# A change to a kernel

A Trainium2 kernel in raw Bass. Each change is traced through the code before it is run; then its result is given, and at the end why.

## The inputs

From the reference program:

~~~python
D_MODEL = 1024
BATCH = 1
SEQ = 1024
DEPTH = 2
DEC_BATCH = 1
DEC_SEQ = 64
PAST_LEN = 256
CHUNK = 64
QBLOCK = 128
ROPE_THETA = 500000.0
EPS = 1e-6
HEAD_DIM = 64
ROT_DIM = HEAD_DIM // 4
A_HEADS = 8
A_KV_HEADS = 2
IDX_HEADS = 8
IDX_DIM = 32
IDX_ROT = IDX_DIM // 4
TOPK_MAX = 256
B_HEADS = 8
Q_RANK = 256
KV_RANK = 128
B_NOPE = 64
B_ROPE = 32
B_VDIM = 64
C_HEADS = 8
D_HEADS = 8
D_FF = 2816
CONV_W = 3
N_EVEN = (DEPTH + 1) // 2
N_ODD = DEPTH // 2
EVEN_SPLIT = [A_HEADS * HEAD_DIM, A_KV_HEADS * HEAD_DIM, A_KV_HEADS * HEAD_DIM,
              IDX_HEADS * IDX_DIM, IDX_DIM, IDX_HEADS, Q_RANK, KV_RANK, B_ROPE]
ODD_SPLIT = [C_HEADS * HEAD_DIM] * 3 + [C_HEADS] + [D_HEADS * HEAD_DIM] * 3
EVEN_IN = sum(EVEN_SPLIT)
ODD_IN = sum(ODD_SPLIT)
EVEN_MIX = A_HEADS * HEAD_DIM + B_HEADS * B_VDIM
ODD_MIX = (C_HEADS + D_HEADS) * HEAD_DIM
kernel_name = 'hybrid_dsa_mla_fox_stickbreak_convffn_step'
~~~

The reference program's inputs, by name, type and shape:

~~~text
x_prompt: float32 [1, 1024, 1024]
x_sample: float32 [1, 64, 1024]
cache_a_k: float32 [1, 1, 256, 2, 64]
cache_a_v: float32 [1, 1, 256, 2, 64]
cache_a_idx_k: float32 [1, 1, 256, 32]
cache_b_latent: float32 [1, 1, 256, 128]
cache_b_rope: float32 [1, 1, 256, 32]
cache_c_k: float32 [1, 1, 256, 8, 64]
cache_c_v: float32 [1, 1, 256, 8, 64]
cache_c_logf: float32 [1, 1, 256, 8]
cache_d_k: float32 [1, 1, 256, 8, 64]
cache_d_v: float32 [1, 1, 256, 8, 64]
state_ffn_conv: float32 [2, 1, 2, 2816]
g_mix: float32 [2, 1024]
g_ffn: float32 [2, 1024]
g_final: float32 [1024]
w_in_even: float32 [1, 1024, 1480]
g_b_q: float32 [1, 256]
g_b_kv: float32 [1, 128]
w_b_uq: float32 [1, 256, 768]
w_b_ukv: float32 [1, 128, 1024]
w_o_even: float32 [1, 1024, 1024]
w_in_odd: float32 [1, 1024, 3080]
b_forget: float32 [1, 8]
w_o_odd: float32 [1, 1024, 1024]
w_up: float32 [2, 1024, 5632]
w_conv: float32 [2, 3, 2816]
b_conv: float32 [2, 2816]
w_down: float32 [2, 2816, 1024]
~~~

## The kernel

This version passes the check below. Parts that the changes do not touch are left out, as marked.

~~~python
import math
from contextlib import ExitStack
import concourse.bass as bass
from concourse import mybir
F32 = mybir.dt.float32
F32R = mybir.dt.float32r
BF16 = mybir.dt.bfloat16
ALU = mybir.AluOpType
ACT = mybir.ActivationFunctionType
AX_X = mybir.AxisListType.X
ds = bass.ds
P = 128
D = 1024
KD = D // P
SEQ, DEC, PAST = 1024, 64, 256
# ... lines 16 to 22 left out
A_IN, C_IN, D_IN = 1480, 1544, 1536
TOPK_P, TOPK_S = 256, 80
QR, KVR = 256, 128
FF = 2816
NF = FF // P
# ... lines 28 to 31 left out
FROM = 1
class Phase:
    free = []
    last = []
    def __init__(self, nc, name, reset_by="pool"):
        self.nc, self.name, self.ctx, self.sems, self.reset_by = nc, name, ExitStack(), [], reset_by
# ... lines 38 to 41 left out
        Phase.last = self.sems
        return self.ctx.__exit__(*a)
    def sb(self, name, shape, dt=F32):
        return self.ctx.enter_context(self.nc.sbuf_tensor(f"{self.name}_{name}", shape, dt))
    def twin(self, name, shape):
        return twin(self.nc, self.ctx, f"{self.name}_{name}", shape)
    def ps(self, name, shape=(P, 512), dt=F32):
        return self.ctx.enter_context(self.nc.psum_tensor(f"{self.name}_{name}", list(shape), dt))
    def sem(self, name):
        self.sems.append(Phase.free.pop(0))
        return self.sems[-1]
# ... lines 53 to 76 left out
        Phase.last = []
        return self.ctx.enter_context(self.nc.Block())
    @staticmethod
    def provide(nc, ctx):
        Phase.free = [ctx.enter_context(nc.semaphore(f"stage_sem{j}")) for j in range(SEMAPHORES)]
        shared = {x: ctx.enter_context(nc.semaphore(x)) for x in SHARED}
        Phase.unset, Phase.last = Phase.free + list(shared.values()), []
# ... lines 84 to 115 left out
    def __init__(self, ph, nc, consts, x, g_dram):
        self.nc, self.x = nc, x
        self.ident = consts["ident"]
        self.g_dram = g_dram
        self.junk = ph.sb("junk", [P, D], BF16)
        self.hn = ph.sb("hn", [P, D])
        self.gT = ph.sb("gT", [P, KD])
        self.eps = consts["eps"]
        self.stat = ph.sb("stat", [P, 3])
        self.tp = [ph.ps("ht0"), ph.ps("ht1")]
        self.g_in = ph.sem("g_in")
        self.ssq = ph.sem("ssq")
        self.rt = ph.sem("rt")
        self.rinv = ph.sem("rinv")
        self.hn_ready = ph.sem("hn_ready")
        self.ht_ready = ph.sem("ht_ready")
        self.hf_ready = ph.sem("hf_ready")
        self.hi_ready = ph.sem("hi_ready")
        self.lo_ready = ph.sem("lo_ready")
# ... lines 135 to 162 left out
    def dve_scale_g(self, dve, i, lo, n=P):
# ... lines 164 to 177 left out
def three_passes(nc, out, lhs, rhs, first, last, on_top=False):
    (lh, ll), (rh, rl) = lhs, rhs
    nc.tensor.matmul(out, lh, rh, start=first, stop=False, skip_group_check=on_top)
    nc.tensor.matmul(out, lh, rl, start=False, stop=False, skip_group_check=on_top)
    return nc.tensor.matmul(out, ll, rh, start=False, stop=last, skip_group_check=on_top)
# ... lines 183 to 185 left out
FAR = KD - 1
def twin(nc, ctx, name, shape, side="left"):
    raw = ctx.enter_context(nc.sbuf_tensor(name, shape, F32, side=side))
    at = nc.sbuf_top if side == "right" else nc.sbuf_base - 4 * math.prod(shape[1:])
    return raw, nc.alloc_sbuf_tensor_at(f"{name}_r", shape, F32R, offset=at)
class Ahead:
    def __init__(self, shared, name, w_dram, homes, low, late=(), pairs=False, x=None):
        self.w_dram, self.homes, self.low, self.late, self.pairs, self.x = w_dram, homes, low, late, pairs, x
        self.soon = [k for k in range(FAR) if k not in late]
        self.order = self.soon + list(late) + [FAR]
        self.soon_in, self.late_in, self.x_in = (shared[f"{name}_{x}"]
                                        for x in ("soon_in", "late_in", "x_in"))
# ... lines 198 to 201 left out
    def fetch(self, sp, k, home, sem):
        for p, r in self.rows_of(k):
            sp.dma_start(home[p], self.w_dram[r]).then_inc(sem, 16)
# ... lines 205 to 217 left out
def projection(nc, dram, consts, kind, x_src, g_dram, w_dram, dst, out, pre=None):
# ... lines 219 to 226 left out
        sb, sem = ph.sb, ph.sem
        whi = sb("whi", [P, KD, width], F32R)
        wraw, wlo = ph.twin("wlo", [P, KD if pre is None else KD - FAR, width])
        raw_of, low_of = [[w[:, k, :] for k in range(KD if pre is None else KD - FAR)] for w in (wraw, wlo)]
# ... lines 231 to 250 left out
        w_hi, w_lo = sem("w_hi"), sem("w_lo")
# ... lines 252 to 286 left out
        block = ph.block()
        @block.sync
        def _(sp):
            def load_w():
                if pre is not None:
                    pre.fetch(sp, FAR, raw_of[FAR], w_in[0])
                    return
                for g in range(ng):
                    if g == 1:
                        load_cache()
                        load(1)
                    for k in range(KD):
                        c = slice(go[g], go[g] + gw[g])
                        sp.dma_start(raw_of[k][:, c], w_dram[k * P:(k + 1) * P, c]).then_inc(w_in[2 * g + k // 4], 16)
# ... lines 301 to 404 left out
            def high(i, slot):
                if not is_first(i):
                    act.wait_ge(mm_ready, FROM + ng * (i - 1))
                norm.act_hi(act, i, high_of(i, slot), rest_of(i, slot))
# ... lines 409 to 516 left out
            def low(i, slot):
                norm.dve_lo(dve, i, high_of(i, slot), rest_of(i, slot), low_part(i, slot))
# ... lines 519 to 693 left out
TILES = NT + 1
# ... lines 695 to 705 left out
    def __init__(self, order):
        self.order = order
# ... lines 708 to 722 left out
    at, done = {}, 0
    for i in range(len(ALL)):
        n = (2 if i in TWICE else 1) if i <= SEARCH_ENDS else 0
        at[i] = list(range(done, done + n))
# ... lines 727 to 735 left out
        self.of = []
        self.copied_by, self.place = [], []
# ... lines 738 to 756 left out
        return max(j for j, what in self.of[i] if what[0] == "t") + 1
    def copied(self, i, by):
        return max((self.place[j] for j, what in self.of[i] if what[0] == "t" and self.copied_by[j] == by), default=0)
def attention(nc, dram, consts, kind, src, home, fetch=None, soon=None):
# ... lines 761 to 774 left out
        sb, sem = ph.sb, ph.sem
# ... lines 776 to 782 left out
            up = sb("up", [P, n_top], mybir.dt.int32)
# ... lines 784 to 817 left out
        block = ph.block()
# ... lines 819 to 1282 left out
            "spare": sb("top_spare", [P, n])}
# ... lines 1284 to 1289 left out
        sb, sem = ph.sb, ph.sem
# ... lines 1291 to 1295 left out
        block = ph.block()
        qiT, kiT, wi, bias, at, top = (src[x] for x in ("qiT", "kiT", "wi", "bias", "bias_at", "top"))
# ... lines 1298 to 1361 left out
GROUPS = 3 * 32 + 8
# ... lines 1363 to 1366 left out
        sb, sem = ph.sb, ph.sem
# ... lines 1368 to 1373 left out
        high = sb("high", [GROUPS, KEYS], F32R)
        fk, fq = sb("fk", [GROUPS, KEYS], F32R), sb("fq", [GROUPS, TILES * P], F32R)
        place = sb("place", [GROUPS, 4, P], F32R)
# ... lines 1377 to 1379 left out
        filled, grouped, tp_ready, summed, high_done = (sem("filled"), sem("grouped"), sem("tp_ready"), sem("summed"),
                                                        sem("high_done"))
# ... lines 1382 to 1396 left out
        block = ph.block()
# ... lines 1398 to 1497 left out
RING = 4
HALF, QUARTER = TOK // 2, TOK // 4
# ... lines 1500 to 1515 left out
def act_high(nc, act, raw, high, sums, hi, before, batches=range(3)):
# ... lines 1517 to 1521 left out
def dve_low(nc, dve, low, high, sums, hi, lo, j, batches=range(3)):
# ... lines 1523 to 1530 left out
        sb, sem = ph.sb, ph.sem
        whi = sb("whi", [P, KD, D], F32R)
        wraw, wown = ph.twin("wown", [P, D])
        raw_of, low_of = pre.homes + [wraw[:]], pre.low + [wown[:]]
# ... lines 1535 to 1542 left out
        w_in, w_hi, w_lo = sem("w_in"), sem("w_hi"), sem("w_lo")
        tap_in, tap_tp, tap_out = sem("tap_in"), sem("tap_tp"), sem("tap_out")
        half_added = sem("half_added")
        a_hi, a_lo, mm_ready, added = sem("a_hi"), sem("a_lo"), sem("mm_ready"), sem("added")
        up_sums, up_hi, up_lo, folded = sem("up_sums"), sem("up_hi"), sem("up_lo"), sem("folded")
        low, high = nxt["low"], nxt["high"]
        block = ph.block()
# ... lines 1550 to 1553 left out
            def load_x(i):
                if is_last(i):
                    sp.dma_start(xb[i % RING][0:DEC, :], x_src[1]).then_inc(x_in[i % 2], 16)
                else:
                    sp.dma_start(xb[i % RING][:], x_src[0][i * P:(i + 1) * P]).then_inc(x_in[i % 2], 16)
# ... lines 1559 to 1716 left out
def quarter(s, half):
    return half * HALF + s * QUARTER
def gate_columns(t0):
# ... lines 1720 to 1731 stand in the diff
        cv = sb("cv", [P, TOK])
# ... lines 1733 to 1739 stand in the diff
        up_ready, taken, added = sem("up_ready"), sem("taken"), sem("added")
        started, seam, tails = sem("started"), sem("seam"), sem("tails")
        c0_done, c1_done, c2_done, silu_done, a_done = sem("c0"), sem("c1"), sem("c2"), sem("silu"), sem("a_done")
        block = ph.block()
# ... lines 1744 to 1752 left out
        def ready(m, what, s):
            return FROM + 14 * m + 2 * PRODUCTS.index(what) + s + 1
        def taken_of(m, what, s):
            return FROM + 8 * m + 2 * ("c11", "c12", "c22", "c21").index(what) + s + 1
        def added_of(m, what, s):
            return FROM + 6 * m + 2 * ("c11", "c22", "c12").index(what) + s + 1
# ... lines 1759 to 1761 left out
        def _(sp):
            def store(m):
                sp.wait_ge(a_done, FROM + m + 1)
                sp.dma_start(dram["a"][m], U[m % 3][:]).then_inc(a_out[m % 3], 16)
                if m % 2 and m < NF - 2:
                    for j in range(4):
                        sp.wait_ge(pair_summed, FROM + 4 * (m // 2) + j + 1)
                        sp.dma_start(dram["s"][m // 2, j], sums_of[j % 2][:]).then_inc(s_out[j % 2], 16)
            for m in range(1, NF):
                if m >= 2:
                    sp.wait_ge(up_ready, ready(m - 2, "p4", 1))
# ... lines 1773 to 1780 stand in the diff
            t0, t1 = sums_of[0][:], sums_of[1][:]
            for i in range(NG - 1):
# ... lines 1783 to 1790 left out
                pool.wait_ge(s_out[0], FROM + 32 * i + 16)
                pool.wait_ge(pair_summed, FROM + 4 * i + 2)
                g.tensor_tensor(t0, a12, t1, ALU.subtract).then_inc(pair_summed, 1)
# ... lines 1794 to 1799 stand in the diff
            def copy(m, what):
                for s in range(2):
                    of = {"c11": "p1", "c12": "p6", "c22": "p5", "c21": "p4"}[what]
# ... lines 1803 to 1841 left out
            copy(0, "c12")
            high_of("p3")
            copy(0, "c22")
# ... lines 1845 to 1858 stand in the diff
        @block.vector
        def _(dve):
# ... lines 1861 to 1898 left out
            def low_of(what):
                for s in range(2):
                    dve.wait_ge(t_hi, FROM + 2 * PRODUCTS.index(what) + s + 1)
                    v.tensor_tensor(spot(what, s, 1), spot(what, s, 0), moving_high(what, s).bitcast(F32),
                                    ALU.subtract).then_inc(t_lo, 1)
# ... lines 1904 to 1919 left out
            low_of("p4")
            sum_weights(1)
# ... lines 1922 to 1927 stand in the diff
                set_seam(m)
                add(m, "c11")
# ... lines 1930 to 1937 stand in the diff
            keep_tail(NF - 1)
            gated(NF - 1)
        @block.tensor
        def _(pe):
            for m in range(NF):
                for what in PRODUCTS:
                    if m and what in ("p1", "p6", "p7"):
                        pe.wait_ge(lo, FROM + 3 * prepared(m) + ("p1", "p6", "p7").index(what) + 1)
                    for s in range(2):
# ... lines 1947 to 1958 left out
                        for k in range(4):
                            last = three_passes(nc, bank[:, 0:QUARTER], (high[m % 2][:, j, k, :], low[m % 2][1][:, j, k, :]),
# ... lines 1961 to 1969 stand in the diff
def conv_down(nc, dram, consts, layer, first, out, x_next, fetch, spare):
    wdn = dram["w_down"][layer]
# ... lines 1972 to 1991 stand in the diff
        s_in, x_in, plain_in = sem("s_in"), [sem(f"x_in{j}") for j in range(5)], [sem(f"plain_in{j}") for j in range(4)]
        a_hi, a_lo, w_hi, w_lo, w_lo_pool = sem("a_hi"), sem("a_lo"), sem("w_hi"), sem("w_lo"), sem("w_lo_pool")
        s_hi, s_lo, summed = sem("s_hi"), sem("s_lo"), sem("summed")
        plain_hi, plain_lo = sem("plain_hi"), sem("plain_lo")
        ready, added = sem("ready"), sem("added")
        row_ready, row_added, half_added = sem("row_ready"), sem("row_added"), sem("half_added")
        sample_sum, sample_low, sample_out = sem("sample_sum"), sem("sample_low"), sem("sample_out")
# ... lines 1999 to 2004 left out
        block = ph.block()
        rows = [0, NT] + list(range(1, NT))
        def ready_of(i, what, t=0):
            before = 0
            for x in WORK_ORDER:
# ... lines 2010 to 2016 stand in the diff
                if x == what:
                    break
# ... lines 2019 to 2037 stand in the diff
        def sums_stored(sp, pairs):
            for r in range(2):
                sp.wait_ge(s_out[r], FROM + 32 * pairs)
# ... lines 2041 to 2066 stand in the diff
                a = dram["a"][4 * i:4 * i + tiles].rearrange("c p n -> p c n")
                sp.dma_start(sraw[:, 0:tiles], a[:, :, SEQ:TOK]).then_inc(s_in, 16)
            def load_x(j, t0, n0):
                x = dram["att"][t0 * P:(t0 + 4) * P].rearrange("(t p) n -> p t n", p=P)
                sp.dma_start(xres[:, t0:t0 + 4, n0:n0 + 512], x[:, :, n0:n0 + 512]).then_inc(x_in[j], 16)
            def load_plain(j):
# ... lines 2073 to 2091 stand in the diff
            load_x(2, 4, 512)
            load_a(0, "p3")
# ... lines 2094 to 2101 left out
            for i in range(1, CHUNKS):
# ... lines 2103 to 2109 left out
                for what in ("p5", "p3", "p4"):
                    load_a(i, what)
# ... lines 2112 to 2121 stand in the diff
            load_sample(CHUNKS, 2)
# ... lines 2123 to 2128 stand in the diff
                sp.wait_ge(row_added, FROM + 2)
                sp.dma_start(fetch.x[:], xres[:, 0, :]).then_inc(fetch.x_in, 16)
# ... lines 2131 to 2146 left out
        def _(act):
            s_ = nc.scalar
            def high_w(i, what):
# ... lines 2150 to 2180 stand in the diff
                    act.wait_ge(row_added, FROM + 2 * pos + 2)
                    s_.activation(junk[0:n, :], xres[0:n, t, :], ACT.Square, scale=D ** -0.5,
                                  accum_out=stat[0:n, 0, t:t + 1]).then_inc(ssq, 1)
                    act.wait_ge(ssq, FROM + pos + 1)
                    s_.activation(stat[0:n, 1, t:t + 1], stat[0:n, 0, t:t + 1], ACT.Sqrt,
                                  bias=consts["eps"][0:n]).then_inc(rt, 1)
# ... lines 2187 to 2244 stand in the diff
                    v.tensor_tensor(xs, bank[:, 2 * h:2 * h + 2, :], xs, ALU.add).then_inc(added, 1)
# ... lines 2246 to 2254 left out
            def final(pos, t):
# ... lines 2256 to 2259 left out
                if pos >= 2:
# ... lines 2261 to 2271 stand in the diff
                low(i, "p5")
# ... lines 2273 to 2296 left out
            for pos, t in enumerate(rows):
# ... lines 2298 to 2309 left out
                if pos == 0:
                    xs = xres[0:DEC, NT].rearrange("p (g n) -> p g n", g=2)
                    dve.wait_ge(x_in[4], FROM + 16)
                    dve.wait_ge(sample_sum, FROM + 2)
# ... lines 2314 to 2320 stand in the diff
                        dve.wait_ge(g_in, FROM + 16)
                    final(pos - 1, rows[pos - 1])
            if last_layer:
                final(NT, rows[NT])
# ... lines 2325 to 2339 stand in the diff
                        pe.wait_ge(added, added_of(i - 1, "p4", h))
                    if what == "p2" and i:
                        pe.wait_ge(added, added_of(i - 1, "sz"))
                    if what == "p2" and i == 0 and t == NB - 1:
                        pe.wait_ge(tail_out, FROM + 1)
                    if what == "p5":
                        pe.wait_ge(added, added_of(i, "sy" if t else "sx"))
                    if what in ("p6", "p7", "p3", "p4"):
                        pe.wait_ge(added, added_of(i, {"p6": "p1", "p7": "p6", "p3": "p5", "p4": "p7"}[what], h))
# ... lines 2349 to 2355 stand in the diff
                terms = {"sx": [("p1", 0)], "sy": [("p2", 1)], "sz": [("p5", 0), ("p3", 1)]}[what]
# ... lines 2357 to 2363 left out
                last.then_inc(ready, 1)
            nc.tensor.transpose(Y[0:4 * NF, 3 * 512:3 * 512 + P], tail[:].rearrange("p j c -> p (j c)"), consts["ident"][:]).then_inc(tail_tp, 1)
            for i in range(CHUNKS):
# ... lines 2367 to 2373 stand in the diff
            for pos, t in enumerate(rows):
                for g in range(2):
                    j = 2 * pos + g
                    bank = (X if j % 8 >= 4 else Y)[:, (j % 4) * 512:(j % 4 + 1) * 512]
                    if j < 4:
                        pe.wait_ge(added, added_of(CHUNKS - 1, "sz"))
                    elif j < 8:
                        pe.wait_ge(added, added_of(CHUNKS - 1, "p4", (j - 4) // 2))
# ... lines 2382 to 2393 stand in the diff
        shared = Phase.provide(nc, ctx)
        def sb(name, shape, dt=F32):
            return ctx.enter_context(nc.sbuf_tensor(name, shape, dt))
# ... lines 2397 to 2400 left out
        def tensor(stack, name, shape, dt=F32, side="left"):
            return stack.enter_context(nc.sbuf_tensor(name, shape, dt, side=side))
        def homes(stack, name, width):
            return [[w[:, k, :] for k in range(FAR)] for w in twin(nc, stack, name, [P, FAR, width], side="right")]
# ... lines 2405 to 2411 stand in the diff
        dram["a"] = nc.dram_tensor("scratch_a", (NF, P, TOK), F32, kind="Internal").ap()
        dram["s"] = nc.dram_tensor("scratch_s", (NG - 1, 4, P, 512), F32, kind="Internal").ap()
        x0 = (dram["x_prompt"][0], dram["x_sample"][0])
        x1 = (dram["x1"][0:SEQ], dram["x1"][SEQ:TOK])
        far, wo, ff, up = ExitStack(), ExitStack(), ExitStack(), ExitStack()
# ... lines 2417 to 2447 left out
        soon = twin(nc, far, "wc_soon", [P, FAR - 4, C_IN], side="right")
        wc = [[soon[r][:, k, :] for k in range(FAR - 4)] +
              [m[r][:].rearrange("p k t -> p (k t)")[:, j * C_IN:(j + 1) * C_IN] for m in (mixed_a, mixed_b) for j in range(2)]
              for r in range(2)]
# ... lines 2452 to 2515 left out
    arrays, dram, out = {}, {}, {}
    for name, a in [(n, _np.ascontiguousarray(inputs[n])) for n in _INS] + list(_constants().items()):
        arrays[f"in_{name}_dram"] = a
        dram[name] = nc.dram_tensor(f"in_{name}_dram", a.shape, _mybir.dt.from_np(a.dtype), kind="ExternalInput").ap()
# ... lines 2520 to 2522 left out
        dram[name] = nc.dram_tensor(f"scratch_{name}", shape, F32, kind="Internal").ap()
# ... lines 2524 to 2526 left out
~~~

## The check

Each version is built for the chip and then run in the instruction-level simulator with its race detector on. The run must end, and the outputs must be finite and agree with the reference within bounds. A version can fail by a data race, a semaphore race, a deadlock, NaN or inf, wrong values, a read of memory that it has not written, or a refusal by the build. The simulator fills memory that was never written with NaN and refuses most reads of bytes that still belong to an earlier tile.

## Change 1, to the kernel above

~~~diff
--- before.py
+++ after.py
@@ -1720,12 +1720,55 @@
     if t0 + QUARTER <= SEQ:
         return [(2 + t0, 0, QUARTER)]
     return [(2 + t0, 0, SEQ - t0), (SEAM + 2, SEQ - t0, DEC)]
+SLOT_BYTES = 4 * 2 * 512
+SUMS_AT = 7 * SLOT_BYTES
+TH_AT = SUMS_AT + 4 * 3 * 4 * HALF
+TH_STEP = 4 * 4 * HALF
+XRES_AT = TH_AT + 3 * TH_STEP
+MAP_BYTES = XRES_AT + 4 * TILES * D
+PLACES = ("p1", "p2", "p6", "p7", "p5", "p3", "p4")
+class Slots:
+    fixed = {"w_lo_p1": 0, "w_hi_p1": SLOT_BYTES, "a_lo_p1": 2 * SLOT_BYTES, "a_hi_p1": 3 * SLOT_BYTES,
+             "w_lo_p2": 4 * SLOT_BYTES, "w_hi_p2": 5 * SLOT_BYTES, "a_lo_p2": 6 * SLOT_BYTES, "a_hi_p2": TH_AT,
+             "b11": TH_AT + SLOT_BYTES, "b12": TH_AT + TH_STEP, "b22": TH_AT + TH_STEP + SLOT_BYTES,
+             "t1": TH_AT + 2 * TH_STEP, "w_lo_p6": TH_AT + 2 * TH_STEP + SLOT_BYTES,
+             "w_hi_p6": SUMS_AT, "a_lo_p6": SUMS_AT + SLOT_BYTES, "a_hi_p6": SUMS_AT + 2 * SLOT_BYTES,
+             "b21": SUMS_AT + 3 * SLOT_BYTES, "w_lo_p5": SUMS_AT + 2 * TH_STEP, "w_hi_p5": SUMS_AT + 2 * TH_STEP + SLOT_BYTES}
+    def __init__(self, nc, layer, base):
+        self.nc, self.layer, self.base, self.made = nc, layer, base, {}
+        for name, at in self.fixed.items():
+            self.place(name, base + at)
+        self.xres = nc.alloc_sbuf_tensor_at(f"xres{layer}", [P, TILES, D], F32, offset=base + XRES_AT)
+    def place(self, name, at):
+        self.made[name] = [self.nc.alloc_sbuf_tensor_at(f"{name}{x}{self.layer}", [P, 2, 512], dt, offset=at)
+                           for x, dt in (("_f", F32), ("_r", F32R))]
+    def raw(self, name):
+        return self.made[name][0][:]
+    def split(self, name):
+        return self.made[name][1][:]
+    def high(self, name):
+        return self.made[name][1][:].bitcast(F32)
+def w_block(dram, layer, i, name):
+    k, n = divmod(("b11", "b12", "b21", "b22").index(name), 2)
+    w = dram["w_down"][layer][4 * i * P:4 * (i + 1) * P].rearrange("(q k p) n -> p q k n", k=2, p=P)
+    return w[:, :, k, n * 512:(n + 1) * 512]
+def a_block(dram, i, what):
+    if what in ("p1", "p2", "p4"):
+        k, t0 = {"p1": (0, 0), "p2": (1, 0), "p4": (1, 512)}[what]
+        return dram["a"][4 * i:4 * (i + 1)].rearrange("(q k) p n -> p q k n", k=2)[:, :, k, t0:t0 + 512]
+    return dram["s"][2 * i:2 * i + 2].rearrange("q j p n -> p q j n")[:, :, ("p5", "p6", "p3", "p7").index(what)]
 def conv_up(nc, dram, consts, layer, hT, first):
     with Phase(nc, f"up_{layer}") as ph:
         sb, sem = ph.sb, ph.sem
+        assert nc.sbuf_base == first["base"] + TH_AT
+        th = sb("th", [P, 7, 4, HALF], F32R)
         low = [first["low"], ph.twin("low1", [P, 7, 4, P])]
         high = [first["high"], sb("high1", [P, 7, 4, P], F32R)]
-        th = sb("th", [P, 7, 4, HALF], F32R)
+        slots = Slots(nc, layer, first["base"])
+        first["slots"] = slots
+        soon_in = {x: sem(f"soon_{x}") for x in ("w_p1", "a_p1", "w_p2", "a_p2", "b11", "b12", "b22", "a_p6", "b21", "x0", "x1")}
+        soon_hi, soon_lo, soon_sum, soon_pool = sem("soon_hi"), sem("soon_lo"), sem("soon_sum"), sem("soon_pool")
+        SOON = ("w_p1", "a_p1", "w_p2", "a_p2", "w_p6", "a_p6")
         G = [sb(f"G{s}", [P, CW]) for s in range(2)]
         U = [sb(f"U{s}", [P, TOK]) for s in range(3)]
         sums_of = [sb(f"sum{s}", [P, 512]) for s in range(2)]
@@ -1733,7 +1776,9 @@
         tap, st = first["taps"]
         tail, a_out, s_out = first["tail"], first["a_out"], first["s_out"]
         pair_summed = sem("pair_summed")
-        banks = {x: [[ph.ps(f"{x}{s}{j}") for j in range(2)] for s in range(2)] for x in "xy"}
+        X = first["X"] = first["keep"].enter_context(nc.psum_tensor(f"X{layer}", [P, 4 * 512], F32))
+        banks = {x: [[X[:, (2 * k + j) * 512:(2 * k + j + 1) * 512] for j in range(2)],
+                     [ph.ps(f"{x}{j}")[:] for j in range(2)]] for k, x in enumerate("xy")}
         raw_in = [sem("raw_in0"), sem("raw_in1")]
         sums, hi, lo = sem("sums"), sem("hi"), sem("lo")
         t_hi, t_lo = sem("t_hi"), sem("t_lo")
@@ -1773,8 +1818,30 @@
                 load_up(sp, dram, layer, m, low[m % 2], raw_in[m % 2])
                 if m >= 2:
                     store(m - 2)
-            for m in (NF - 2, NF - 1):
-                store(m)
+            def load_soon(name, what, block, of):
+                sp.wait_ge(up_ready, ready(*of))
+                sp.dma_start(slots.raw(name), block).then_inc(soon_in[what], 16)
+            for r in range(3):
+                sp.wait_ge(a_out[r], FROM + 16)
+            for r in range(2):
+                sp.wait_ge(s_out[r], FROM + 64)
+            load_soon("w_lo_p1", "w_p1", w_block(dram, layer, 0, "b11"), (NF - 2, "p4", 1))
+            load_soon("a_lo_p1", "a_p1", a_block(dram, 0, "p1"), (NF - 2, "p4", 1))
+            load_soon("w_lo_p2", "w_p2", w_block(dram, layer, 0, "b21"), (NF - 2, "p4", 1))
+            load_soon("a_lo_p2", "a_p2", a_block(dram, 0, "p2"), (NF - 2, "p4", 1))
+            load_soon("b11", "b11", w_block(dram, layer, 0, "b11"), (NF - 1, "p1", 1))
+            load_soon("b12", "b12", w_block(dram, layer, 0, "b12"), (NF - 1, "p2", 1))
+            load_soon("b22", "b22", w_block(dram, layer, 0, "b22"), (NF - 1, "p2", 1))
+            store(NF - 2)
+            load_soon("a_lo_p6", "a_p6", a_block(dram, 0, "p6"), (NF - 1, "p5", 1))
+            load_soon("b21", "b21", w_block(dram, layer, 0, "b21"), (NF - 1, "p5", 1))
+            for j, what in enumerate(("p5", "p7")):
+                sp.wait_ge(up_ready, ready(NF - 1, what, 1))
+                sp.dma_start(slots.xres[:, 2 * j:2 * j + 2, :],
+                             dram["att"][2 * j * P:(2 * j + 2) * P].rearrange("(t p) n -> p t n", p=P)).then_inc(soon_in[f"x{j}"], 16)
+            store(NF - 1)
+            for what in ("b21", "x0", "x1"):
+                sp.wait_ge(soon_in[what], FROM + 16)
         @block.gpsimd
         def _(pool):
             g = nc.gpsimd
@@ -1794,6 +1861,15 @@
                 pool.wait_ge(s_out[1], FROM + 32 * i + 16)
                 pool.wait_ge(pair_summed, FROM + 4 * i + 3)
                 g.tensor_tensor(t1, a11, a21, ALU.subtract).then_inc(pair_summed, 1)
+            pool.wait_ge(soon_in["b11"], FROM + 16)
+            pool.wait_ge(soon_in["b12"], FROM + 16)
+            pool.wait_ge(up_ready, ready(NF - 1, "p6", 1))
+            g.tensor_tensor(slots.raw("t1"), slots.raw("b12"), slots.raw("b11"), ALU.subtract).then_inc(soon_sum, 1)
+            pool.wait_ge(soon_in["b22"], FROM + 16)
+            pool.wait_ge(soon_sum, FROM + 1)
+            g.tensor_tensor(slots.raw("b11"), slots.raw("b22"), slots.raw("t1"), ALU.subtract).then_inc(soon_sum, 1)
+            pool.wait_ge(soon_hi, FROM + 5)
+            g.tensor_tensor(slots.split("w_lo_p6"), slots.raw("b11"), slots.high("w_hi_p6"), ALU.subtract).then_inc(soon_pool, 1)
         @block.scalar
         def _(act):
             s_ = nc.scalar
@@ -1845,14 +1921,31 @@
             high_of("p4")
             weights(1, range(3))
             copy(0, "c21")
+            def soon(what):
+                if what == "w_p6":
+                    act.wait_ge(soon_sum, FROM + 2)
+                else:
+                    act.wait_ge(soon_in[what], FROM + 16)
+                if what in ("a_p2", "w_p6"):
+                    act.wait_ge(up_ready, ready(NF - 1, "p1" if what == "a_p2" else "p5", 1))
+                of = "b11" if what == "w_p6" else what[0] + "_lo" + what[1:]
+                s_.activation(slots.split(what[0] + "_hi" + what[1:]), slots.raw(of), ACT.Copy).then_inc(soon_hi, 1)
             for m in range(1, NF):
                 first_tap(m - 1)
                 copy(m, "c11")
                 silu(m - 1)
                 copy(m, "c12")
                 weights(m + 1, (0, 1))
+                if m == NF - 1:
+                    soon("w_p1")
+                    soon("a_p1")
+                    soon("w_p2")
+                    soon("a_p2")
                 copy(m, "c22")
                 weights(m + 1, (2,))
+                if m == NF - 1:
+                    soon("w_p6")
+                    soon("a_p6")
                 copy(m, "c21")
             first_tap(NF - 1)
             silu(NF - 1)
@@ -1922,6 +2015,10 @@
             weights(1, (0, 1))
             add(0, "c12")
             weights(1, (2,))
+            def soon(what):
+                dve.wait_ge(soon_hi, FROM + SOON.index(what) + 1)
+                lo, hi = what[0] + "_lo" + what[1:], what[0] + "_hi" + what[1:]
+                v.tensor_tensor(slots.split(lo), slots.raw(lo), slots.high(hi), ALU.subtract).then_inc(soon_lo, 1)
             for m in range(1, NF):
                 taps(m - 1)
                 keep_tail(m - 1)
@@ -1930,8 +2027,15 @@
                 gated(m - 1)
                 sum_weights(m + 1)
                 weights(m + 1, (0,))
+                if m == NF - 1:
+                    soon("w_p1")
+                    soon("a_p1")
                 add(m, "c22")
                 weights(m + 1, (1,))
+                if m == NF - 1:
+                    soon("w_p2")
+                    soon("a_p2")
+                    soon("a_p6")
                 add(m, "c12")
                 weights(m + 1, (2,))
             taps(NF - 1)
@@ -1961,9 +2065,16 @@
                                                 (moving_high(what, s)[:, k, :], spot(what, s, 1)[:, k, :]),
                                                 what in ("p1", "p2", "p5") and k == 0, k == 3, True)
                         last.then_inc(up_ready, 1)
+            pe.wait_ge(soon_lo, FROM + 2)
+            pe.wait_ge(taken, taken_of(NF - 2, "c21", 1))
+            pe.wait_ge(added, added_of(NF - 2, "c12", 1))
+            for t, bank in enumerate(banks["x"][0] + banks["y"][0]):
+                c = slice(t * P, (t + 1) * P)
+                for q in range(2):
+                    three_passes(nc, bank[:], (slots.split("a_hi_p1")[:, q, c], slots.split("a_lo_p1")[:, q, c]),
+                                 (slots.split("w_hi_p1")[:, q], slots.split("w_lo_p1")[:, q]), q == 0, q == 1, True)
 CHUNKS = (NG - 1) // 2
 WORK_ORDER = ("p1", "p2", "sx", "sy", "p6", "p5", "p7", "p3", "sz", "p4")
-PLACES = ("p1", "p2", "p6", "p7", "p5", "p3", "p4")
 NB = 4
 def prepared_order(i):
     return ("p1", "p2", "p6", "p5", "p7", "p3", "p4") if i == 0 else PLACES
@@ -1972,20 +2083,21 @@
     last_layer = x_next is None
     with Phase(nc, f"dn_{layer}") as ph:
         sb, sem = ph.sb, ph.sem
-        xres = sb("xres", [P, TILES, D])
-        alow = ph.twin("alow", [P, 7, 2, 512])
-        ahigh = sb("ahigh", [P, 7, 2, 512], F32R)
-        wlow = ph.twin("wlow", [P, 4, 2, 512])
-        whigh = sb("whigh", [P, 7, 2, 512], F32R)
-        if spare is None:
-            wmore, raw = sb("wmore", [P, 3, 2, 512], F32R), sb("raw", [P, 5, 2, 512])
-        else:
-            raw = nc.alloc_sbuf_tensor_at(f"raw{layer}", [P, 5, 2, 512], F32, offset=spare)
-            wmore = nc.alloc_sbuf_tensor_at(f"wmore{layer}", [P, 3, 2, 512], F32R, offset=spare + 20 * 1024)
+        assert nc.sbuf_base == first["base"]
+        sb("map", [P, MAP_BYTES // 4])
+        slots = first["slots"]
+        xres = slots.xres
+        more = [f"{x}_{y}_{what}" for what in ("p3", "p4") for x in "aw" for y in ("lo", "hi")]
+        if spare is not None:
+            for j, name in enumerate(more):
+                slots.place(name, spare + j * SLOT_BYTES)
+        for name in ["a_lo_p5", "a_hi_p5"] + [f"{x}_{y}_p7" for x in "aw" for y in ("lo", "hi")] + (more if spare is None else []):
+            sb(name, [P, 2, 512])
+            slots.place(name, nc.sbuf_base - SLOT_BYTES)
         sraw, stk = sb("sraw", [P, 4, DEC]), sb("stk", [P, 4, P], F32R)
         sacc = sb("sacc", [P, 3, 512])
         rowbuf = sb("rowbuf", [P, P])
-        X, Y = ph.ps("X", (P, 4 * 512)), ph.ps("Y", (P, 4 * 512))
+        X, Y = first["X"], ph.ps("Y", (P, 4 * 512))
         a_out, s_out, tail = first["a_out"], first["s_out"], first["tail"]
         a_in = {x: sem(f"a_in_{x}") for x in PLACES}
         b_in = {x: sem(f"b_in_{x}") for x in ("b11", "b12", "b21", "b22")}
@@ -2010,7 +2122,7 @@
                 if x == what:
                     break
                 before += 1 if x[0] == "s" else NB
-            return FROM + (7 * NB + 3) * i + before + t + 1
+            return FROM + (7 * NB + 3) * i + before + t + 1 - 1 * NB
         def added_of(i, what, half=0):
             before = 0
             for x in WORK_ORDER:
@@ -2019,19 +2131,20 @@
                 before += 1 if x[0] == "s" else 2
             return FROM + 17 * i + before + half + 1
         def split_of(i, what):
-            return FROM + 7 * i + prepared_order(i).index(what) + 1
+            return FROM + 7 * i + prepared_order(i).index(what) + 1 - 3
         def pool_split_of(i, what):
-            return FROM + 5 * i + prepared_order(i)[2:].index(what) + 1
+            return FROM + 5 * i + prepared_order(i)[2:].index(what) + 1 - 1
         def free_after(i, what):
             return ready_of(i, {"p1": "sy", "p2": "sy", "p5": "sz", "p3": "sz"}[what]) if what in ("p1", "p2", "p5", "p3") \
                 else ready_of(i, what, NB - 1)
-        def place(what):
-            return PLACES.index(what)
+        def sum_of(i, what):
+            return FROM + 4 * i + ("p5", "p6", "p7", "p4").index(what) + 1 - 2
+        def low_of(i, what):
+            return FROM + 2 * i + ("p1", "p2").index(what) + 1 - 2
+        def loaded(i, what):
+            return FROM + 16 * (i if what in ("p1", "p2", "p6", "b11", "b12", "b21", "b22") else i + 1)
         def w_source(what):
-            return raw[:, {"p1": 0, "p2": 2, "p6": 0, "p5": 4, "p7": 1, "p3": 3, "p4": 2}[what]]
-        def w_low(what):
-            j = place(what)
-            return wlow[1][:, j] if j < 4 else wmore[:, j - 4]
+            return slots.raw({"p1": "b11", "p2": "b21", "p6": "b11", "p5": "t1", "p7": "b12", "p3": "b22", "p4": "b21"}[what])
         def a_stored(sp, tiles):
             for r in range(3):
                 sp.wait_ge(a_out[r], FROM + 16 * len(range(r, tiles, 3)))
@@ -2041,26 +2154,15 @@
         @block.sync
         def _(sp):
             def load_w(i, name):
-                j = ("b11", "b12", "b21", "b22").index(name)
-                k, n = divmod(j, 2)
-                if i:
-                    if name == "b11":
-                        sp.wait_ge(summed, FROM + 4 * i)
-                    else:
-                        sp.wait_ge(w_lo_pool, pool_split_of(i - 1, {"b12": "p7", "b22": "p3", "b21": "p4"}[name]))
-                w = wdn[4 * i * P:4 * (i + 1) * P].rearrange("(q k p) n -> p q k n", k=2, p=P)
-                sp.dma_start(raw[:, j], w[:, :, k, n * 512:(n + 1) * 512]).then_inc(b_in[name], 16)
+                if name == "b11":
+                    sp.wait_ge(summed, sum_of(i - 1, "p4"))
+                else:
+                    sp.wait_ge(w_lo_pool, pool_split_of(i - 1, {"b12": "p7", "b22": "p3", "b21": "p4"}[name]))
+                sp.dma_start(slots.raw(name), w_block(dram, layer, i, name)).then_inc(b_in[name], 16)
             def load_a(i, what):
                 if i:
                     sp.wait_ge(ready, free_after(i - 1, what))
-                to = alow[0][:, place(what)]
-                if what in ("p1", "p2", "p4"):
-                    k, t0 = {"p1": (0, 0), "p2": (1, 0), "p4": (1, 512)}[what]
-                    a = dram["a"][4 * i:4 * (i + 1)].rearrange("(q k) p n -> p q k n", k=2)[:, :, k, t0:t0 + 512]
-                else:
-                    j = ("p5", "p6", "p3", "p7").index(what)
-                    a = dram["s"][2 * i:2 * i + 2].rearrange("q j p n -> p q j n")[:, :, j]
-                sp.dma_start(to, a).then_inc(a_in[what], 16)
+                sp.dma_start(slots.raw(f"a_lo_{what}"), a_block(dram, i, what)).then_inc(a_in[what], 16)
             def load_sample(i, tiles=4):
                 if i:
                     sp.wait_ge(ready, ready_of(i - 1, "sz"))
@@ -2073,19 +2175,8 @@
                 sp.wait_ge(ready, free_after(CHUNKS - 1, PLACES[j]))
                 n, k = divmod(j, 2)
                 rows_w = wdn[(NF - 2 + k) * P:(NF - 1 + k) * P, n * 512:(n + 1) * 512]
-                sp.dma_start(wlow[0][:, j, 0], rows_w).then_inc(plain_in[j], 16)
-                sp.dma_start(alow[0][:, j, 0], dram["a"][NF - 2 + k][:, n * 512:(n + 1) * 512]).then_inc(plain_in[j], 16)
-            load_w(0, "b11")
-            a_stored(sp, 4)
-            sums_stored(sp, 2)
-            load_a(0, "p1")
-            load_w(0, "b12")
-            load_w(0, "b21")
-            load_a(0, "p2")
-            load_w(0, "b22")
-            load_x(0, 0, 0)
-            load_a(0, "p6")
-            load_x(1, 0, 512)
+                sp.dma_start(slots.raw(f"w_lo_{PLACES[j]}")[:, 0], rows_w).then_inc(plain_in[j], 16)
+                sp.dma_start(slots.raw(f"a_lo_{PLACES[j]}")[:, 0], dram["a"][NF - 2 + k][:, n * 512:(n + 1) * 512]).then_inc(plain_in[j], 16)
             load_sample(0)
             load_a(0, "p5")
             load_a(0, "p7")
@@ -2112,10 +2203,6 @@
                 if i == 1 and fetch is not None:
                     for k in range(FAR - 4):
                         fetch.fetch(sp, k, fetch.homes[k], fetch.soon_in)
-            if fetch is not None:
-                sp.wait_ge(w_lo_pool, pool_split_of(CHUNKS - 1, "p4"))
-                for k in (FAR - 4, FAR - 3):
-                    fetch.fetch(sp, k, fetch.homes[k], fetch.soon_in)
             a_stored(sp, NF)
             for j in range(4):
                 load_plain(j)
@@ -2123,6 +2210,9 @@
             if last_layer:
                 sp.dma_start(g_final[:], dram["g_final"].unsqueeze(0).to_broadcast([P, D])).then_inc(g_in, 16)
             if fetch is not None:
+                sp.wait_ge(ready, ready_of(CHUNKS - 1, "sz"))
+                for k in (FAR - 4, FAR - 3):
+                    fetch.fetch(sp, k, fetch.homes[k], fetch.soon_in)
                 sp.wait_ge(ready, ready_of(CHUNKS - 1, "p4", NB - 1))
                 for k in (FAR - 2, FAR - 1):
                     fetch.fetch(sp, k, fetch.homes[k], fetch.soon_in)
@@ -2150,31 +2240,34 @@
                 if i:
                     act.wait_ge(ready, free_after(i - 1, what))
                 if what in ("p1", "p2", "p3"):
-                    act.wait_ge(b_in[{"p1": "b11", "p2": "b21", "p3": "b22"}[what]], FROM + 16 * (i + 1))
-                else:
-                    act.wait_ge(summed, FROM + 4 * i + ("p5", "p6", "p7", "p4").index(what) + 1)
-                s_.activation(whigh[:, place(what)], w_source(what), ACT.Copy).then_inc(w_hi, 1)
+                    name = {"p1": "b11", "p2": "b21", "p3": "b22"}[what]
+                    act.wait_ge(b_in[name], loaded(i, name))
+                elif sum_of(i, what) > FROM:
+                    act.wait_ge(summed, sum_of(i, what))
+                s_.activation(slots.split(f"w_hi_{what}"), w_source(what), ACT.Copy).then_inc(w_hi, 1)
             def high_a(i, what):
-                act.wait_ge(a_in[what], FROM + 16 * (i + 1))
-                j = place(what)
-                s_.activation(ahigh[:, j], alow[0][:, j], ACT.Copy).then_inc(a_hi, 1)
+                act.wait_ge(a_in[what], loaded(i, what))
+                s_.activation(slots.split(f"a_hi_{what}"), slots.raw(f"a_lo_{what}"), ACT.Copy).then_inc(a_hi, 1)
             def high_sample(i, tiles=4):
                 act.wait_ge(s_in, FROM + 16 * (i + 1))
                 s_.activation(stk[:, 0:tiles, 0:DEC], sraw[:, 0:tiles], ACT.Copy).then_inc(s_hi, 1)
             for i in range(CHUNKS):
-                for what in prepared_order(i):
+                if i == 0:
+                    high_sample(0)
+                for what in prepared_order(i)[0 if i else 3:]:
                     high_w(i, what)
                     high_a(i, what)
-                    if what == ("p7" if i else "p6"):
+                    if i and what == "p7":
                         high_sample(i)
             for j in range(4):
                 act.wait_ge(plain_in[j], FROM + 32)
-                s_.activation(whigh[:, j, 0], wlow[0][:, j, 0], ACT.Copy).then_inc(plain_hi, 1)
-                s_.activation(ahigh[:, j, 0], alow[0][:, j, 0], ACT.Copy).then_inc(plain_hi, 1)
+                for x in "wa":
+                    s_.activation(slots.split(f"{x}_hi_{PLACES[j]}")[:, 0], slots.raw(f"{x}_lo_{PLACES[j]}")[:, 0],
+                                  ACT.Copy).then_inc(plain_hi, 1)
             high_sample(CHUNKS, 2)
             s_.preload_act_table_set("sqrt_and_others")
             act.wait_ge(sample_sum, FROM + 2)
-            s_.activation(alow[0][0:DEC, place("p5")], sacc[DEC:P, 1:3], ACT.Copy).then_inc(sample_low, 1)
+            s_.activation(slots.raw("a_lo_p5")[0:DEC], sacc[DEC:P, 1:3], ACT.Copy).then_inc(sample_low, 1)
             if last_layer:
                 for pos, t in enumerate(rows):
                     n = queries(t)
@@ -2187,58 +2280,59 @@
         @block.gpsimd
         def _(pool):
             g = nc.gpsimd
-            b11, b12, b21, b22, t1 = (raw[:, j] for j in range(5))
+            b11, b12, b21, b22, t1 = (slots.raw(name) for name in ("b11", "b12", "b21", "b22", "t1"))
             def low_w(i, what):
                 pool.wait_ge(w_hi, split_of(i, what))
-                g.tensor_tensor(w_low(what), w_source(what), whigh[:, place(what)].bitcast(F32),
+                g.tensor_tensor(slots.split(f"w_lo_{what}"), w_source(what), slots.high(f"w_hi_{what}"),
                                 ALU.subtract).then_inc(w_lo_pool, 1)
             for i in range(CHUNKS):
                 order = prepared_order(i)
-                pool.wait_ge(b_in["b11"], FROM + 16 * (i + 1))
-                pool.wait_ge(b_in["b12"], FROM + 16 * (i + 1))
                 if i:
+                    pool.wait_ge(b_in["b11"], loaded(i, "b11"))
+                    pool.wait_ge(b_in["b12"], loaded(i, "b12"))
                     pool.wait_ge(w_lo_pool, pool_split_of(i - 1, "p5"))
-                g.tensor_tensor(t1, b12, b11, ALU.subtract).then_inc(summed, 1)
-                pool.wait_ge(b_in["b22"], FROM + 16 * (i + 1))
-                pool.wait_ge(w_lo, FROM + 2 * i + 1)
-                pool.wait_ge(summed, FROM + 4 * i + 1)
-                g.tensor_tensor(b11, b22, t1, ALU.subtract).then_inc(summed, 1)
-                low_w(i, "p6")
+                    g.tensor_tensor(t1, b12, b11, ALU.subtract).then_inc(summed, 1)
+                    pool.wait_ge(b_in["b22"], loaded(i, "b22"))
+                    pool.wait_ge(w_lo, low_of(i, "p1"))
+                    pool.wait_ge(summed, sum_of(i, "p5"))
+                    g.tensor_tensor(b11, b22, t1, ALU.subtract).then_inc(summed, 1)
+                    low_w(i, "p6")
                 g.tensor_tensor(b12, b22, b12, ALU.subtract).then_inc(summed, 1)
                 low_w(i, order[3])
                 low_w(i, order[4])
                 low_w(i, "p3")
-                pool.wait_ge(b_in["b21"], FROM + 16 * (i + 1))
-                pool.wait_ge(w_lo, FROM + 2 * i + 2)
-                pool.wait_ge(summed, FROM + 4 * i + 2)
+                if i:
+                    pool.wait_ge(b_in["b21"], loaded(i, "b21"))
+                    pool.wait_ge(w_lo, low_of(i, "p2"))
+                    pool.wait_ge(summed, sum_of(i, "p6"))
                 g.tensor_tensor(b21, b21, b11, ALU.subtract).then_inc(summed, 1)
                 low_w(i, "p4")
         @block.vector
         def _(dve):
             v = nc.vector
             def low(i, what):
-                j = place(what)
-                dve.wait_ge(a_hi, split_of(i, what))
-                v.tensor_tensor(alow[1][:, j], alow[0][:, j], ahigh[:, j].bitcast(F32), ALU.subtract).then_inc(a_lo, 1)
-                if what in ("p1", "p2"):
-                    dve.wait_ge(w_hi, split_of(i, what))
-                    v.tensor_tensor(w_low(what), w_source(what), whigh[:, j].bitcast(F32), ALU.subtract).then_inc(w_lo, 1)
+                for x, hi, lo in (("a", a_hi, a_lo), ("w", w_hi, w_lo)) if what in ("p1", "p2") else (("a", a_hi, a_lo),):
+                    dve.wait_ge(hi, split_of(i, what))
+                    of = slots.raw(f"a_lo_{what}") if x == "a" else w_source(what)
+                    v.tensor_tensor(slots.split(f"{x}_lo_{what}"), of, slots.high(f"{x}_hi_{what}"), ALU.subtract).then_inc(lo, 1)
             def low_sample(i, tiles=4):
                 dve.wait_ge(s_hi, FROM + i + 1)
                 v.tensor_tensor(stk[:, 0:tiles, DEC:P], sraw[:, 0:tiles], stk[:, 0:tiles, 0:DEC].bitcast(F32),
                                 ALU.subtract).then_inc(s_lo, 1)
             def low_plain(j):
                 dve.wait_ge(plain_hi, FROM + 2 * j + 2)
-                v.tensor_tensor(wlow[1][:, j, 0], wlow[0][:, j, 0], whigh[:, j, 0].bitcast(F32), ALU.subtract).then_inc(plain_lo, 1)
-                v.tensor_tensor(alow[1][:, j, 0], alow[0][:, j, 0], ahigh[:, j, 0].bitcast(F32), ALU.subtract).then_inc(plain_lo, 1)
+                for x in "wa":
+                    lo, hi = f"{x}_lo_{PLACES[j]}", f"{x}_hi_{PLACES[j]}"
+                    v.tensor_tensor(slots.split(lo)[:, 0], slots.raw(lo)[:, 0], slots.high(hi)[:, 0], ALU.subtract).then_inc(plain_lo, 1)
             def add(i, what):
                 bank = (X if what in ("p1", "p6", "p7", "p4") else Y)[:].rearrange("p (t n) -> p t n", t=NB)
                 t0, n0, j = {"p1": (0, 0, 0), "p2": (0, 0, 0), "p6": (0, 512, 1), "p3": (0, 512, 1),
                              "p5": (4, 512, 2), "p7": (4, 512, 2), "p4": (4, 0, 3)}[what]
-                if i == 0:
+                if i == 0 and j >= 2:
                     dve.wait_ge(x_in[j], FROM + 16)
                 for h in range(2):
-                    dve.wait_ge(ready, ready_of(i, what, 2 * h + 1))
+                    if ready_of(i, what, 2 * h + 1) > FROM:
+                        dve.wait_ge(ready, ready_of(i, what, 2 * h + 1))
                     if what in ("p2", "p3", "p7"):
                         dve.wait_ge(added, added_of(i, {"p2": "p1", "p3": "p6", "p7": "p5"}[what], h))
                     xs = xres[:, t0 + 2 * h:t0 + 2 * h + 2, n0:n0 + 512]
@@ -2261,11 +2355,8 @@
                     dve.wait_ge(x_out[pos % 2], FROM + 16 * (pos // 2))
                 v.scalar_tensor_tensor(y[0:n, pos % 2, :], xres[0:n, t, :], stat[0:n, 2, t:t + 1], g_final[0:n, :], ALU.mult,
                                        ALU.mult).then_inc(y_ready, 1)
-            low(0, "p1")
-            low(0, "p2")
             dve.wait_ge(tail_tp, FROM + 1)
             v.tensor_copy(rowbuf[0:4 * NF, 0:P], Y[0:4 * NF, 3 * 512:3 * 512 + P]).then_inc(tail_out, 1)
-            low(0, "p6")
             for i in range(CHUNKS):
                 add(i, "p1")
                 low_sample(i)
@@ -2314,7 +2405,7 @@
                     v.tensor_tensor(xs, sacc[0:DEC, 1:3], xs, ALU.add).then_inc(sample_out, 1)
                     dve.wait_ge(sample_low, FROM + 1)
                     dve.wait_ge(sample_out, FROM + 1)
-                    v.tensor_tensor(xs, alow[0][0:DEC, place("p5")], xs, ALU.add).then_inc(sample_out, 1)
+                    v.tensor_tensor(xs, slots.raw("a_lo_p5")[0:DEC], xs, ALU.add).then_inc(sample_out, 1)
                     dve.wait_ge(sample_out, FROM + 2)
                 if last_layer and pos:
                     if pos == 1:
@@ -2325,15 +2416,15 @@
         @block.tensor
         def _(pe):
             def operands(what, q):
-                j = place(what)
-                return whigh[:, j, q, :], w_low(what)[:, q, :]
+                return slots.split(f"w_hi_{what}")[:, q, :], slots.split(f"w_lo_{what}")[:, q, :]
             def product(i, what):
                 bank = X if what in ("p1", "p6", "p7", "p4") else Y
-                pe.wait_ge(a_lo, split_of(i, what))
-                if what in ("p1", "p2"):
-                    pe.wait_ge(w_lo, FROM + 2 * i + ("p1", "p2").index(what) + 1)
-                else:
-                    pe.wait_ge(w_lo_pool, pool_split_of(i, what))
+                if i or what not in ("p2", "p6"):
+                    pe.wait_ge(a_lo, split_of(i, what))
+                    if what in ("p1", "p2"):
+                        pe.wait_ge(w_lo, low_of(i, what))
+                    else:
+                        pe.wait_ge(w_lo_pool, pool_split_of(i, what))
                 for t in range(NB):
                     h = t // 2
                     if what == "p1" and i:
@@ -2349,7 +2440,7 @@
                     c = slice(t * P, (t + 1) * P)
                     for q in range(2):
                         last = three_passes(nc, bank[:, t * 512:(t + 1) * 512],
-                                            (ahigh[:, place(what), q, c], alow[1][:, place(what), q, c]),
+                                            (slots.split(f"a_hi_{what}")[:, q, c], slots.split(f"a_lo_{what}")[:, q, c]),
                                             operands(what, q), what in ("p1", "p2", "p5") and q == 0, q == 1, True)
                     last.then_inc(ready, 1)
             def sample(i, what):
@@ -2367,7 +2458,7 @@
                 for what in WORK_ORDER:
                     if what[0] == "s":
                         sample(i, what)
-                    else:
+                    elif i or what not in ("p1",):
                         product(i, what)
             pe.wait_ge(plain_lo, FROM + 8)
             pe.wait_ge(s_lo, FROM + CHUNKS + 1)
@@ -2382,12 +2473,13 @@
                     else:
                         pe.wait_ge(row_added, FROM + j - 7)
                     for c in range(2):
-                        wc = (whigh[:, 2 * g + c, 0, :], wlow[1][:, 2 * g + c, 0, :])
+                        wc = tuple(slots.split(f"w_{x}_{PLACES[2 * g + c]}")[:, 0, :] for x in ("hi", "lo"))
                         if t == NT:
                             last = stacked_passes(nc, bank, stk[:, c, :], wc, c == 0, c == 1)
                         else:
                             ac, q = 2 * (t // 4) + c, slice((t % 4) * P, (t % 4 + 1) * P)
-                            last = three_passes(nc, bank, (ahigh[:, ac, 0, q], alow[1][:, ac, 0, q]), wc, c == 0, c == 1)
+                            of = tuple(slots.split(f"a_{x}_{PLACES[ac]}")[:, 0, q] for x in ("hi", "lo"))
+                            last = three_passes(nc, bank, of, wc, c == 0, c == 1)
                     last.then_inc(row_ready, 1)
 def hybrid_step(nc, dram, out):
     with ExitStack() as ctx:
@@ -2405,7 +2497,7 @@
         def ffn_state(layer):
             return {"taps": [tensor(ff, f"tap{layer}", [P, 4 * NF]), tensor(ff, f"st{layer}", [P, 2 * NF])],
                     "tail": tensor(ff, f"tail{layer}", [P, 4, NF]),
-                    "low": twin(nc, up, f"low{layer}", [P, 7, 4, P]), "high": tensor(up, f"high{layer}", [P, 7, 4, P], F32R),
+                    "keep": ff, "base": nc.sbuf_base, "low": twin(nc, up, f"low{layer}", [P, 7, 4, P]), "high": tensor(up, f"high{layer}", [P, 7, 4, P], F32R),
                     "sums": twin(nc, up, f"sums{layer}", [P, 3, 4, HALF]),
                     "raw_in": shared[f"raw_in{layer}"], "a_out": [shared[f"a_out{layer}{s}"] for s in range(3)],
                     "s_out": [shared[f"s_out{layer}{s}"] for s in range(2)]}
~~~

### Trace

1. Hunks in order.
   - New constants and class `Slots`: F32/F32R alias pairs at fixed offsets from `base`, plus `xres`.
   - `conv_up`: `th` moves ahead of `low1`/`high1`; 15 new semaphores; `X` goes into `keep`, and `banks[..][0]` is carved from it.
   - Sync: early loads of chunk 0 between the last stores.
   - Pool: t1, the p6 weight and its low part. Scalar and vector: `soon`. PE: p1 of chunk 0 into X.
   - `conv_down`: slots replace alow/ahigh/wlow/whigh/raw/wmore; counts shift by -NB, -3, -1, -2, -2; the first loads, splits and p1 go; the fetches of FAR-4 and FAR-3 move later.
   - `ffn_state`: `keep` and `base`.

2. Layout in bytes from `base`. SLOT_BYTES is 4096. low0 is 7*4*128*4 = 14336 and high0 the same, together 28672 = SUMS_AT. sums is 3*4*544*4 = 26112, so TH_AT = 54784. `base` is evaluated in the dict before low, high and sums, so the first assert agrees if nothing else lies on the left side, which is in lines left out. th is 7*8704 = 60928, ending at 115712. XRES_AT = 80896 is th[3]; xres ends at 117760, past th by 2048 bytes in low1. Only tiles 0 to 3 are loaded early: 16384 bytes, inside th[3] and th[4].

3. Are low0/high0 free when the first four loads land? They wait for `ready(NF - 2, "p4", 1)`, m = 20, the last even m; m = 21 uses index 1. The loop's last `load_up` is m = 21, into low[1]. The PE waited on `lo` for m = 20, so all weight preparation there is earlier. Slots 0 to 28672 are covered, including `a_hi_p1` at 12288..16384, which straddles low0 and high0. Closed by that wait.

4. Slots in th and sums. `a_hi_p2` and `b11` sit in th[0]: both wait for p1 of m = 21. `b12` and `b22` sit in th[1] (8704..16896 of 17408): both wait for p2. `t1` and `w_lo_p6` sit in th[2]: the pool waits for p6, and for soon_hi 5, which follows p5. `w_hi_p6`, `a_lo_p6`, `a_hi_p6` and `b21` cover sums 0..16384, that is sums[0] and sums[1]: all follow p5. x0 (th[3]) waits for p5, x1 (th[3], th[4]) for p7. `PRODUCTS` and `spot` are in lines left out; the waits fit an order p1, p2, p6, p5, p7, p3, p4.

5. Are the DRAM sources stored? Chunk 0 reads tiles 0 to 3, yet `sp.wait_ge(a_out[r], FROM + 16)` covers only tiles 0 to 2; tile 3 is the second increment of a_out[0], and the old code waited for 32. Can tile 3 still be in flight? U has three buffers, so the write of tile 6 into U[0] must follow the store of tile 3, and sync has passed `a_done` for tile 19 in `store(19)`. That orders it. s_out at 64 covers two pairs, matching `s[0:2]`.

6. Cycle check at m = 21.
   - Sync waits for p1 and p2, then `store(20)` needs gated(20). The vector engine reaches that before any `soon`, and silu(20), which it needs, the scalar engine issues earlier.
   - Scalar `soon("a_p2")` waits for p1, already required by c11. `soon("w_p6")`, after copy c22, waits for soon_sum 2: the pool needs b11, b12, b22 and p6. `soon("a_p6")` needs its load after p5 and store(20).
   - Vector `soon("a_p6")` follows add c22 and waits for soon_hi 6.
   - The loads and splits wait on nothing later than p5 and gated(20), so no cycle appears. The scalar order w_p1, a_p1, w_p2, a_p2, w_p6, a_p6 equals `SOON`.

7. Pool: t1 = b12 - b11, then b11 = b22 - t1 after soon_sum 1, then the low part after soon_hi 5, which follows soon_sum 2. Each same-engine read-after-write has a wait, as the Trainium skill requires for the GPSIMD cores.

8. PE p1 into X. `banks["x"][0] + banks["y"][0]` are banks 0, 1, 2, 3 of X, one per t. The waits are taken c21 and added c12 of m = 20, each the last of its kind for that m. The bank choice is in lines left out; a first index of m % 2 fits. Each t starts at q == 0, so by the PSUM page the first matmul clears and sets the bits of its own bank, and p6 later adds to them. PSUM totals 4 + 4 banks in both phases.

9. These matmuls carry no increment, and `add(0, "p1")` skips its wait since ready_of(0,p1,3) = FROM+4-4 = FROM. Likewise soon_lo 5 and soon_pool are never awaited. What orders them is the end of one block and the start of the next, where the passing phases also hand over reused SBUF between engines. Loads not consumed in `conv_up` (b21, x0, x1) are waited for explicitly by sync.

10. Counts in `conv_down`.
   - ready: i = 0 gives 24 product increments plus 3, against 31 - 4 = 27.
   - split_of: four at i = 0 (p5 at +1, p4 at +4), then p1 of i = 1 at 7+1-3 = 5.
   - pool_split_of: p5 at +1, then p6 of i = 1 at 5+1-1 = 5.
   - sum_of: p7 at +1, p4 at +2, next p5 at 4+1-2 = 3.
   - low_of: p1 of i = 1 at +1. loaded: b-blocks 16*i, p5/p7/p3/p4 16*(i+1).
   - At i = 4: split_of(4,p4) = 28+7-3 = 32 = 4+4*7. All agree.

11. Chunk 0 operands. sx uses the p1 weights, split in `conv_up`. p2 and p6 skip their waits, with both parts made earlier. w_hi_p5 reads t1 with no wait: sum_of is FROM-1, and t1 predates the block. b12 = b22 - b12 uses blocks already waited for by the pool. Next b11 load waits for sum_of(0,p4) = +2, after its last reader.

12. Fetch homes. With `spare`, p3 takes the first 16 KiB and p4 the next. FAR-4 and FAR-3 now wait for the last sz, after p3's products and sample; the other two wait for p4. The plain rows use p1, p2, p6 and p7, all elsewhere. `a_lo_p5` as scratch is [64,2,512], matching.

13. Resources. `conv_up` now names about 34 semaphores; `conv_down` names 39 in the printed lines, so the pool suffices if it is returned per phase. SBUF in `conv_down` grows by 3072 bytes, 139264 to 142336; the total cannot be formed from the printed lines.

14. No printed line yields a fault. The riskiest access is the unsignalled p1 in X read by `add(0, "p1")`, closed by the block boundary; the semaphore supply and the two base asserts stay in lines left out. A pass is forecast.

Verdict before the run: it passes the check (chance of passing: 75 in 100).

### Result

The version passed the check. It also gave the right result on a Trainium2 chip.

## Why change 1 passed

A near version read memory that it had not written, or went out of bounds:

~~~text
RuntimeError: Attempt to read data for sbuf tensor w_hi_p1_f0_9328 (id: 140) accessed memory that's potentially conflicting with
  - w_hi_p1_r0_9329 (line 1743, 
~~~

From that version to this one (the hunks that bear on the fault; 3 others are left out):

~~~diff
--- before.py
+++ after.py
@@ -1747,4 +1747,6 @@
     def split(self, name):
         return self.made[name][1][:]
+    def high(self, name):
+        return self.made[name][1][:].bitcast(F32)
 def w_block(dram, layer, i, name):
     k, n = divmod(("b11", "b12", "b21", "b22").index(name), 2)
@@ -1869,5 +1870,5 @@
             g.tensor_tensor(slots.raw("b11"), slots.raw("b22"), slots.raw("t1"), ALU.subtract).then_inc(soon_sum, 1)
             pool.wait_ge(soon_hi, FROM + 5)
-            g.tensor_tensor(slots.split("w_lo_p6"), slots.raw("b11"), slots.raw("w_hi_p6"), ALU.subtract).then_inc(soon_pool, 1)
+            g.tensor_tensor(slots.split("w_lo_p6"), slots.raw("b11"), slots.high("w_hi_p6"), ALU.subtract).then_inc(soon_pool, 1)
         @block.scalar
         def _(act):
@@ -2018,5 +2019,5 @@
                 dve.wait_ge(soon_hi, FROM + SOON.index(what) + 1)
                 lo, hi = what[0] + "_lo" + what[1:], what[0] + "_hi" + what[1:]
-                v.tensor_tensor(slots.split(lo), slots.raw(lo), slots.raw(hi), ALU.subtract).then_inc(soon_lo, 1)
+                v.tensor_tensor(slots.split(lo), slots.raw(lo), slots.high(hi), ALU.subtract).then_inc(soon_lo, 1)
             for m in range(1, NF):
                 taps(m - 1)
@@ -2283,5 +2284,5 @@
             def low_w(i, what):
                 pool.wait_ge(w_hi, split_of(i, what))
-                g.tensor_tensor(slots.split(f"w_lo_{what}"), w_source(what), slots.raw(f"w_hi_{what}"),
+                g.tensor_tensor(slots.split(f"w_lo_{what}"), w_source(what), slots.high(f"w_hi_{what}"),
                                 ALU.subtract).then_inc(w_lo_pool, 1)
             for i in range(CHUNKS):
@@ -2314,5 +2315,5 @@
                     dve.wait_ge(hi, split_of(i, what))
                     of = slots.raw(f"a_lo_{what}") if x == "a" else w_source(what)
-                    v.tensor_tensor(slots.split(f"{x}_lo_{what}"), of, slots.raw(f"{x}_hi_{what}"), ALU.subtract).then_inc(lo, 1)
+                    v.tensor_tensor(slots.split(f"{x}_lo_{what}"), of, slots.high(f"{x}_hi_{what}"), ALU.subtract).then_inc(lo, 1)
             def low_sample(i, tiles=4):
                 dve.wait_ge(s_hi, FROM + i + 1)
@@ -2323,5 +2324,5 @@
                 for x in "wa":
                     lo, hi = f"{x}_lo_{PLACES[j]}", f"{x}_hi_{PLACES[j]}"
-                    v.tensor_tensor(slots.split(lo)[:, 0], slots.raw(lo)[:, 0], slots.raw(hi)[:, 0], ALU.subtract).then_inc(plain_lo, 1)
+                    v.tensor_tensor(slots.split(lo)[:, 0], slots.raw(lo)[:, 0], slots.high(hi)[:, 0], ALU.subtract).then_inc(plain_lo, 1)
             def add(i, what):
                 bank = (X if what in ("p1", "p6", "p7", "p4") else Y)[:].rearrange("p (t n) -> p t n", t=NB)
~~~

Each entry of `Slots.made` is two tensors at one offset: `_f` in F32 and `_r` in F32R. `soon` on the scalar engine writes the rounded high part through `slots.split(...)`, the `_r` name. The low part is the raw block minus that high part, so the vector engine must read those bytes back as F32.

The easy break is to read them under the `_f` name. The near version did so with `slots.raw(hi)`, and its message says that a read of `w_hi_p1_f0_9328` conflicts with `w_hi_p1_r0_9329`. The failing read is likely the vector `soon("w_p1")`, the first printed reader of that slot; the message is cut off before it names the instruction.

What keeps it right is `return self.made[name][1][:].bitcast(F32)`, used as `slots.high(hi)`: the same bytes, read through the tensor that wrote them. The pool subtraction for `w_lo_p6`, `low_w`, `low` and `low_plain` take the same form.

Raw blocks are safe: the DMA, or the pool for `t1` and the rewritten blocks, writes `slots.raw(...)` and the subtraction reads that name before writing `split`. The rule, that a read must use the name that last wrote the bytes, is inferred from the message and the repair.

The trace in hindsight. The forecast was right, but no step tested under which name the high parts are read, so the near version's risk stayed unexamined; the pass settles it. Steps 9 to 11 closed the handed-over chunk 0: `ready_of(0,p1,3)` is FROM and chunk 0 adds 24 + 3 = 27.

Step 6 is false in "wait on nothing later than p5 and gated(20)": the x1 load waits for `p7`, as step 4 itself says. No cycle follows, since that load comes after those of `a_p6` and `b21`.

Step 7 finds the waits but overstates the requirement: the GPSIMD page asks for one where a Pool instruction reads partitions that a different core wrote in the preceding Pool instruction, and these subtractions read the same partitions that they wrote.

Steps 2, 4, 5, 8 and 13 rested partly on left-out lines: the first base assert, `PRODUCTS` and `spot`, the wait before U is rewritten, the bank index, the semaphore supply. The pass settles that the asserts and the supply hold.

To carry over. When a change lays F32 and F32R tensors over one offset, check for every read which of the two names last wrote those bytes, and that the read goes through that name, with a bitcast where it must read them back in the other type.
